# A change to a kernel

A Trainium2 kernel in raw Bass. Each change is traced through the code before it is run; then its result is given, and at the end why.

## The inputs

From the reference program:

~~~python
D_MODEL = 1024
BATCH = 1
SEQ = 1024
DEPTH = 1
MLA_HEADS = 8
MLA_NOPE = 64
MLA_ROPE = 32
MLA_V = 64
MLA_QK = MLA_NOPE + MLA_ROPE
MLA_Q_RANK = 256
MLA_KV_RANK = 128
RET_HEADS = 4
RET_DK = 64
RET_DV = 128
CHUNK = 128
Q_BLOCK = 128
D_FF = 4 * D_MODEL
ROPE_BASE = 10000.0
EPS = 1e-5
MLA_WIDTH = MLA_HEADS * MLA_V
RET_WIDTH = RET_HEADS * RET_DV
MIX_WIDTH = MLA_WIDTH + RET_WIDTH
ALPHA = (2.0 * DEPTH) ** 0.25
BETA = (8.0 * DEPTH) ** -0.25
IN_SPLITS = (MLA_Q_RANK, MLA_KV_RANK, MLA_ROPE,
             RET_HEADS * RET_DK, RET_HEADS * RET_DK, RET_WIDTH, RET_WIDTH)
IN_WIDTH = sum(IN_SPLITS)
IN_OFFSETS = tuple(int(v) for v in np.cumsum(IN_SPLITS)[:-1])
DEPTH_2 = 2
GRID_W = 64
CTX_LEN = 256
EPS_2 = 1e-6
A_WIDTH = D_MODEL // 2
A_CONV_W = 31
B_GROUPS = 4
B_WIDTH = D_MODEL // 2
B_GROUP_DIM = B_WIDTH // B_GROUPS
C_WIDTH = D_MODEL // 2
C_CONV_W = 3
HEAD_DIM = 64
N_Q_HEADS = (D_MODEL // 2) // HEAD_DIM
N_KV_HEADS = max(N_Q_HEADS // 4, 1)
WINDOW = 128
def setup_inputs(seed=0):
    out = dict(first_inputs(seed))
    for name, value in second_inputs(seed + 1).items():
        if name != "x":
            out[name + "_2"] = value
    return out
def setup_inputs(seed=0):
    import zlib
    import numpy as np
    out = dict(_drawn_inputs(seed))
    spreads = {}
    factors = {'ln_in_b': 2.671,
     'b_ada': 5.873,
     'mla_q_norm': 8.0,
     'w_uq': 7.744,
     'mla_kv_norm': 8.0,
     'ret_gn_g': 8.0,
     'ret_gn_b': 8.0,
     'ln1_b': 2.723,
     'ln2_b': 2.805,
     'ctx_2': 44.679,
     'c_ctx_2': 3.06,
     'e_norm_2': 8.0,
     'e_b_mod_2': 5.225,
     'e_a_conv_b_2': 8.0,
     'e_a_ln_g_2': 8.0,
     'e_a_ln_b_2': 8.0,
     'e_a_pw_b_2': 8.0,
     'o_norm_2': 7.707,
     'o_b_mod_2': 3.638,
     'o_sink_2': 8.0,
     'final_norm_2': 24.638}
    for name, (base, spread) in spreads.items():
        noise = np.random.default_rng([zlib.crc32(name.encode()), seed]).standard_normal(out[name].shape)
        drawn = base * np.exp(spread * noise) if base else spread * noise
        out[name] = __import__('jax').numpy.asarray(drawn.astype(out[name].dtype))
    for name, factor in factors.items():
        out[name] = (out[name] * factor).astype(out[name].dtype)
    return out
~~~

## The kernel

This version passes the check below. Parts that the changes do not touch are left out, as marked.

~~~python
from contextlib import ExitStack
import concourse.bass as bass
import numpy as np
from concourse import mybir
F32 = mybir.dt.float32
F32R = mybir.dt.float32r
BF16 = mybir.dt.bfloat16
I32 = mybir.dt.int32
ALU = mybir.AluOpType
ACT = mybir.ActivationFunctionType
AX = mybir.AxisListType
P = 128
D = 1024
KT = D // P
SEQ = 1024
CTX = 256
# ... lines 17 to 21 left out
N_Q, HEAD = 8, 64
GRID_W = 64
CONV_W = 31
# ... lines 25 to 105 left out
def build_program(nc, A, out):
    ctx = ExitStack()
    with ctx:
# ... lines 109 to 113 left out
        def S(name):
            mine = named.setdefault(current[0], {})
            if name not in mine:
                mine[name] = banks_of_signals[current[0] % 2][len(mine)]
            return mine[name]
# ... lines 119 to 124 left out
        X = at("X", [P, KT, SEQ], F32, 0)
# ... lines 126 to 136 left out
        MASKS = keep("MASKS", [P, 3 * P], BF16)
        V = keep("V", [P, N_VEC], F32)
# ... lines 139 to 144 left out
        KC = keep("KC", [P, CTX], F32)
# ... lines 146 to 150 left out
        ROW = {n: keep(n, [P, 8], F32) for n in ("NMX", "NB", "SUM", "RDEN", "ESINK")}
# ... lines 152 to 154 left out
        def Z(name, shape, dt, offset_kb):
            return at(name, shape, dt, z0 + int(offset_kb * kb))
# ... lines 157 to 159 left out
        G = [ctx.enter_context(nc.psum_tensor(f"G{s}", [P, 1024], F32)) for s in range(2)]
        M = [ctx.enter_context(nc.psum_tensor(f"M{s}", [P, 1024], F32)) for s in range(2)]
# ... lines 162 to 170 left out
        moved = whole("moved")
        def vec(name, i=0, n=1):
            return V[:, VEC[name] + i:VEC[name] + i + n]
        stages = []
        count = {"raw": 0, "unit": 0, "dma": 0}
        def stage(name, progs, raw=None, units=0, dmas=(), per_unit=1):
            n_raw = sum(2 * n for n, _ in raw or [])
            stages.append(dict(name=name, progs=progs, raw=raw or [], r0=count["raw"], u0=count["unit"],
                               units=units, per_unit=per_unit, dmas=list(dmas), dma_end=count["dma"] + 16 * len(dmas)))
            count["raw"] += n_raw
            count["unit"] += units
            count["dma"] += 16 * len(dmas)
        def info(name):
            return next(s for s in stages if s["name"] == name)
# ... lines 185 to 202 left out
        def gemm_unit(pe, s, u2, T, acts, order=range(KT), ready=None):
            hi, lo = acts
# ... lines 205 to 217 left out
        def lead_in(name, T, signal, tiles=range(KT), freed=None):
# ... lines 219 to 225 left out
        def gemm_pairs(pe, u0, n_pairs, T, acts, after=None, led=False):
# ... lines 227 to 274 left out
        def with_ada(sp, r0, n, unit, first):
            for j in range(n):
                r2 = r0 // 2 + 2 * (j // 2)
                load_unit(sp, r2, j % 2, unit(j), RAW[j % 2][:])
                c0 = (first + j) * P
                load_unit(sp, r2 + 1, j % 2, A["w_ada"][:, c0:c0 + P].rearrange("(k p) n -> p k n", p=P),
                          RAW[j % 2][:])
        def h_act(act, tag, ready, T, src, scale, shift, hh=None):
            for f in range(KT):
# ... lines 284 to 286 left out
                act.activation(T32[f % 2][:, :T], src(f), ACT.Identity, bias=shift(f),
                               scale=scale(f)).then_inc(S(tag + "_t32"), 1)
# ... lines 289 to 295 left out
        NT = SEQ // P
# ... lines 297 to 304 left out
        def start_dve(dve):
# ... lines 306 to 345 left out
            dve.tensor_tensor(MODA[:, 16:24], G[1][:, 0:8], vec("b_ada", 16, 8), ALU.add).then_inc(S("mod_in"), 1)
        def start_act(act):
            act.wait_ge(moved, info("start")["dma_end"])
            act.activation(CACT[:], vec("c", 0, 8), ACT.Silu).then_inc(S("c_act"), 1)
            act.activation(C2ACT[:].rearrange("p k c -> p (k c)"), vec("c2", 0, 16), ACT.Silu).then_inc(S("c_act"), 1)
            act.wait_ge(S("li_mv"), NT)
            act.activation(SD[:, 0:NT], MV[:, 0:NT, 1], ACT.Sqrt, bias=vec("eps1"), scale=1.0).then_inc(S("li_sd"), 1)
# ... lines 353 to 395 left out
        def win_dve(dve):
            u0 = info("win")["u0"]
            mod_begin(dve)
            for j, dst in enumerate(win_dst):
                ada_rows(dve, "win", j)
                unit_ready(dve, u0 + j)
                dve.tensor_copy(dst, G[j % 2][:]).then_inc(unit_freed[j % 2], 1)
# ... lines 403 to 408 left out
            dve.tensor_scalar(MODA[:, 32:40], MODA[:, 32:40], 1.0, 1.0 / ALPHA, ALU.add, ALU.mult).then_inc(S("one_plus"), 1)
# ... lines 410 to 431 left out
        def trig_dve(dve):
            dve.wait_ge(moved, info("trig")["dma_end"])
# ... lines 434 to 441 left out
            for q, (inv, sin, cos) in enumerate((("inv_ret", SINR, COSR), ("inv_mla", SINM, COSM))):
# ... lines 443 to 450 left out
                dve.tensor_scalar(cos[:], cos[:], -2.0, 1.0, ALU.mult, ALU.add).then_inc(S("tr_cos"), 1)
        def trig_act(act):
            for q, (sin, cos) in enumerate(((SINR, COSR), (SINM, COSM))):
                act.wait_ge(S("tr_ang"), q + 1)
                act.activation(sin[:], ANG[:], ACT.Sin).then_inc(S("tr_sin"), 1)
                act.activation(cos[:], ANG[:], ACT.Sin, scale=0.5).then_inc(S("tr_sin"), 1)
# ... lines 457 to 459 left out
        def swap_pe(pe, tag, i, tile, swap):
            if i >= 2:
                pe.wait_ge(S(tag + "_mul"), i - 1)
            for n in range(2):
                m = pe.matmul(M[i % 2][:, 512 * n:512 * n + 512], swap, tile[:, 512 * n:512 * n + 512],
                              start=True, stop=True)
            m.then_inc(S(tag + "_sw"), 1)
        def rope_dve(dve, tag, i, tile, cos, sin, tmp):
            dve.wait_ge(S(tag + "_sw"), i + 1)
            if i:
                dve.wait_ge(S(tag + "_rot"), 2 * i)
            dve.tensor_tensor(tmp, M[i % 2][:], sin, ALU.mult).then_inc(S(tag + "_mul"), 1)
            dve.tensor_tensor(tile, tile, cos, ALU.mult).then_inc(S(tag + "_rot"), 1)
            dve.wait_ge(S(tag + "_mul"), i + 1)
            dve.wait_ge(S(tag + "_rot"), 2 * i + 1)
            dve.tensor_tensor(tile, tile, tmp, ALU.add).then_inc(S(tag + "_rot"), 1)
# ... lines 476 to 485 left out
        def rpre_pe(pe):
            pe.wait_ge(moved, info("rpre")["dma_end"])
# ... lines 488 to 509 left out
        def rpre_act(act):
            for j in range(2):
                act.wait_ge(S("rk_tr"), j + 1)
                for hh in range(2):
                    act.activation(KZ[:, :, j * P + 64 * hh:j * P + 64 * hh + 64],
                                   M[j][:].rearrange("p (t n) -> p t n", n=P)[:, :, 64 * hh:64 * hh + 64],
                                   ACT.Copy, scale=vec("zeta", 2 * j + hh)).then_inc(S("kz"), 1)
# ... lines 517 to 553 left out
        def ret_dve(dve):
            for c in range(NT):
# ... lines 556 to 565 left out
                if c + 1 < NT:
                    for p in range(2):
# ... lines 568 to 570 left out
                        else:
                            dve.wait_ge(S("ret_state"), 2 * c)
                            dve.wait_ge(S("ret_o"), c)
                            dve.scalar_tensor_tensor(out=STATE[c % 2][:, p, :], in0=STATE[(c - 1) % 2][:, p, :],
                                                     scalar=vec("g_chunk", p), in1=kv, op0=ALU.mult,
                                                     op1=ALU.add).then_inc(S("ret_state"), 1)
# ... lines 577 to 585 left out
            dve.reciprocal(RS[:], SD[:]).then_inc(S("ret_rs"), 1)
# ... lines 587 to 593 left out
            for h in range(RET_HEADS):
# ... lines 595 to 597 left out
                dve.tensor_tensor(HL[:, 4 + h, :], RG[:, h, :], HH[:, 4 + h, :].bitcast(F32),
                                  ALU.subtract).then_inc(S("ret_lo"), 1)
        T32R = [Z(f"T32R{s}", [P, SEQ], F32, 80 + 4 * s) for s in range(2)]
        def ret_act(act):
# ... lines 602 to 607 left out
            act.activation(SD[:], MV[:, :, 1], ACT.Sqrt, bias=vec("eps1"), scale=1.0).then_inc(S("ret_sd"), 1)
            for h in range(RET_HEADS):
# ... lines 610 to 612 left out
                act.activation(T32R[h % 2][:], M[h % 2][:], ACT.Identity, bias=vec("gn_b", h),
                               scale=vec("gn_g", h)).then_inc(S("ret_t32"), 1)
                act.wait_ge(S("ret_gate"), h + 1)
                act.activation(HH[:, 4 + h, :], RG[:, h, :], ACT.Copy).then_inc(S("ret_hi"), 1)
# ... lines 617 to 638 left out
        def lat_act(act):
            for i, t in enumerate((QC[:, 0, :], QC[:, 1, :], KVC[:])):
                act.activation(LSQ[i][:], t, ACT.Square).then_inc(S("lat_sq"), 1)
            for i, n in enumerate((256, 128)):
                act.wait_ge(S("lat_ms"), i + 1)
                act.activation(LR[i][:], M[i][:], ACT.Sqrt, bias=vec("eps1"), scale=1.0 / n).then_inc(S("lat_sd"), 1)
        def lat_pe(pe):
# ... lines 646 to 652 left out
            pe.wait_ge(moved, info("lat")["dma_end"])
# ... lines 654 to 657 left out
        def lat_dve(dve):
            for i in range(2):
                dve.wait_ge(S("lat_sd"), i + 1)
                dve.reciprocal(LR[i][:], LR[i][:]).then_inc(S("lat_r"), 1)
# ... lines 662 to 670 left out
            for s in range(2):
                dve.tensor_tensor(KH[s][r, :], KR[r, :], LTMP[r, :], ALU.add).then_inc(S("lat_k"), 1)
        stage("lat", dict(act=lat_act, pe=lat_pe, dve=lat_dve), dmas=[(SWAPM[:], A["swap_mla"])])
        SCALE_M = MLA_QK ** -0.5
        causal, before = MASKS[:, P:2 * P], MASKS[:, 2 * P:3 * P]
        identb = MASKS[:, 0:P]
# ... lines 677 to 736 left out
        def mla_dve(dve):
            def pair(i):
                for s in range(2):
# ... lines 740 to 747 left out
                    dve.tensor_tensor(QH[s][r, :], QH[s][r, :], LTMP[r, :], ALU.add).then_inc(S("mla_rot"), 1)
# ... lines 749 to 751 left out
                        dve.tensor_reduce(ROW["NMX"][:, t:t + 1], G[t % 2][:, 0:(t + 1) * P], AX.X, ALU.max)\
# ... lines 753 to 755 left out
                        dve.tensor_scalar(ROW["NB"][:, t:t + 1], ROW["NMX"][:, t:t + 1], -SCALE_M, None, ALU.mult)\
                           .then_inc(S("mla_smax"), 1)
                    def tail(t):
# ... lines 759 to 762 left out
                        dve.reciprocal(ROW["RDEN"][:, t:t + 1], ROW["SUM"][:, t:t + 1]).then_inc(S("mla_rd"), 1)
                    def put(t):
                        need(dve, S("mla_pv"), h8 + (t + 1))
                        need(dve, S("mla_rd"), h8 + (t + 1))
                        dve.tensor_scalar(ATT[:, t, bass.ds(h * MLA_V, MLA_V)],
                                          M[1][:, 512 * (t % 2):512 * (t % 2) + MLA_V], ROW["RDEN"][:, t:t + 1],
                                          None, ALU.mult).then_inc(S("mla_att"), 1)
# ... lines 770 to 778 left out
        def mla_act(act):
            def pair(i):
                for s in range(2):
# ... lines 782 to 784 left out
                    act.activation(QH[s][0:MLA_QK, :], G[0][0:MLA_QK, :], ACT.Copy).then_inc(S("mla_qc"), 1)
                    need(act, S("mla_k"), h + 1)
                    act.activation(KH[s][0:NOPE, :], G[1][0:NOPE, :], ACT.Copy).then_inc(S("mla_kc"), 1)
# ... lines 788 to 790 left out
                    for t in range(NT):
# ... lines 792 to 794 left out
                        act.activation(PR[t % 2][:, 0:(t + 1) * P], G[t % 2][:, 0:(t + 1) * P], ACT.Exp,
                                       bias=ROW["NB"][:, t:t + 1], scale=SCALE_M,
                                       accum_out=ROW["SUM"][:, t:t + 1]).then_inc(S("mla_exp"), 1)
            turns(act, MLA_HEADS // 2, pair)
        def mla_sp(sp):
            def pair(i):
                for s in range(2):
# ... lines 802 to 805 left out
                    sp.dma_start(MWK[s][:], A["w_ukv"][:, bass.ds(h * P, P)]).then_inc(S(f"mla_w{s}"), 16)
            turns(sp, MLA_HEADS // 2, pair)
        stage("mla", dict(act=mla_act, pe=mla_pe, dve=mla_dve, sp_gated=mla_sp))
        def turn_stage(tag, att, tile0, gate=None, tmp=None):
# ... lines 810 to 817 left out
            def dve_(dve):
                for j in range(4):
# ... lines 820 to 829 left out
                    dve.tensor_tensor(HL[:, tile0 + j, :], tmp[j % 2][:], HH[:, tile0 + j, :].bitcast(F32),
                                      ALU.subtract).then_inc(S(tag + "_lo"), 1)
            def act_(act):
                for j in range(4):
                    act.wait_ge(S(tag + "_out"), j + 1)
                    act.activation(HH[:, tile0 + j, :], tmp[j % 2][:], ACT.Copy).then_inc(S(tag + "_hi"), 1)
            stage(tag, dict(act=act_, pe=pe_, dve=dve_))
        turn_stage("mturn", ATT, 0)
        def add_gated(dve, U, f, T, X_, gate):
            unit_ready(dve, U)
            dve.scalar_tensor_tensor(out=X_[:, f, :T], in0=G[U % 2][:, :T], scalar=gate, in1=X_[:, f, :T],
                                     op0=ALU.mult, op1=ALU.add).then_inc(unit_freed[U % 2], 1)
# ... lines 842 to 867 left out
        def ones_sum(pe, dst, T, tiles, ready=None, used=None):
# ... lines 869 to 879 left out
        def norm_stage(tag, X_, T, mean, eps, finish_dve, finish_act, n_tiles=KT, sq=NSQ, r=NR):
# ... lines 881 to 887 left out
            def dve_(dve):
                if mean:
                    dve.wait_ge(S(tag + "_mean"), 1)
                    for f in range(n_tiles):
                        dve.scalar_tensor_tensor(out=tiles[f], in0=M[0][:, :T], scalar=-1.0 / width, in1=tiles[f],
                                                 op0=ALU.mult, op1=ALU.add).then_inc(S(tag + "_c"), 1)
                dve.wait_ge(S(tag + "_sd"), 1)
                dve.reciprocal(r[:, :T], r[:, :T]).then_inc(S(tag + "_r"), 1)
# ... lines 896 to 909 left out
        def ln_finish(g, b, scale=None, shift=None):
            def dve_(dve, tag, r):
                for f in range(KT + 1):
# ... lines 913 to 915 left out
                    if f < KT and scale is not None:
                        dve.wait_ge(S(tag + "_g"), f + 1)
                        dve.tensor_scalar(X[:, f, :], X[:, f, :], vec(b, f), None, ALU.add).then_inc(S(tag + "_x"), 1)
# ... lines 919 to 947 left out
        def ff_mod_add(dve, c, q):
            if ff_mod(q):
                _, bias, dst, j = ff_mod(q)
# ... lines 951 to 969 left out
        def ff_act(act):
            u0 = info("ff")["u0"]
            with act.Fori(0, N_CHUNK) as c:
                for j in range(KT):
# ... lines 974 to 980 left out
                    act.activation(FH[:, j, :], T2[s][:], ACT.Copy).then_inc(S("ff_hi"), 1)
        def ff_dve(dve):
# ... lines 983 to 985 left out
            with dve.Fori(0, N_CHUNK) as c:
                for j in range(KT):
                    ff_mod_rows(dve, c, j)
                    dve.wait_ge(S("ff_hi"), c * 8 + (j + 1))
                    dve.tensor_tensor(FL[:, j, :], T2[j % 2][:], FH[:, j, :].bitcast(F32),
                                      ALU.subtract).then_inc(S("ff_lo"), 1)
                    ff_mod_add(dve, c, j)
                for f in range(KT):
# ... lines 994 to 997 left out
                    dve.scalar_tensor_tensor(out=X[:, f, :], in0=G[s][:], scalar=MODA[:, 40 + f:41 + f],
                                             in1=X[:, f, :], op0=ALU.mult, op1=ALU.add).then_inc(unit_freed[s], 1)
# ... lines 1000 to 1002 left out
            for l, (mod, gain) in enumerate(((MODE, "e_norm"), (MODO, "o_norm"))):
                for c in range(2):
                    dve.scalar_tensor_tensor(out=GS[:, l, :, c], in0=mod[:, 8:16, c], scalar=1.0,
                                             in1=vec(gain, 0, 8), op0=ALU.add, op1=ALU.mult).then_inc(S("gs"), 1)
        def ff_sp(sp, r0):
            with sp.Fori(0, N_CHUNK) as c:
                for q in range(2 * KT):
                    s, f = q % 2, q % KT
                    src = A["w_ff1"][:, bass.ds(c * D + f * P, P)] if q < KT else \
                        A["w_ff2"][bass.ds(c * D, D), f * P:(f + 1) * P]
                    load_unit(sp, ff_r2(c, q), s, src.rearrange("(k p) n -> p k n", p=P), RAW[s][:])
                    if ff_mod(q):
                        w, _, _, j = ff_mod(q)
# ... lines 1016 to 1035 left out
        def even_layer(tag, X_, T, c):
            rms_h(tag + "n", X_, T, 0, c)
            w = T + 2 * PAD
            U = Z(tag + "U", [P, 4, w], F32, 0)
            GA = Z(tag + "GA", [P, 4, T], F32, 17)
            VB = Z(tag + "VB", [P, 4, T], F32, 33)
            GB = Z(tag + "GB", [P, 4, T], F32, 49)
# ... lines 1043 to 1047 left out
            def conv(dve, a, b):
                for q in range(a, b):
                    j, k = divmod(q, CONV_W)
                    src, wk = U[:, j, k:k + T], V[:, VEC["conv_w"] + j * CONV_W + k:VEC["conv_w"] + j * CONV_W + k + 1]
# ... lines 1052 to 1059 left out
                    else:
                        dve.scalar_tensor_tensor(out=ACC[:], in0=src, scalar=wk, in1=ACC[:], op0=ALU.mult,
                                                 op1=ALU.add).then_inc(S(name + "_tap"), 1)
# ... lines 1063 to 1081 left out
            def in_act(act):
# ... lines 1083 to 1088 left out
                for j in range(12):
                    U_ = u0 + 8 + j
                    unit_ready(act, U_)
                    dst = (VB, GB, GA)[j // 4][:, j % 4, :]
# ... lines 1093 to 1111 left out
            def fo_pe(pe):
                pe.wait_ge(moved, info(fn)["dma_end"])
# ... lines 1114 to 1140 left out
            def fo_act(act):
                act.wait_ge(S(fn + "_pq"), 1)
                for q in range(2):
                    act.activation(PQ[:, :, q, :], M[q][:, 0:512].rearrange("p (g n) -> p g n", n=P), ACT.Copy,
                                   scale=float(T) ** -0.5).then_inc(S(fn + "_pqs"), 1)
# ... lines 1146 to 1148 left out
                for g in range(4):
                    if g >= 2:
                        act.wait_ge(S(fn + "_y"), 2 * (g - 1))
                    act.activation(EV[g % 2][:], banks[0][g], ACT.Copy).then_inc(S(fn + "_ev"), 1)
                    act.wait_ge(S(fn + "_gate"), g + 1)
                    act.activation(HH[:, 4 + g, :T], YB[:], ACT.Copy).then_inc(S(fn + "_hi"), 1)
            def fo_dve(dve):
# ... lines 1156 to 1164 left out
                for g in range(4):
# ... lines 1166 to 1168 left out
                    dve.tensor_tensor(YB[:, 0:half], banks[1][g], EV[g % 2][:], ALU.add).then_inc(S(fn + "_y"), 1)
                    dve.scalar_tensor_tensor(out=YB[:, half:T], in0=banks[1][g], scalar=-1.0, in1=EV[g % 2][:],
                                             op0=ALU.mult, op1=ALU.add).then_inc(S(fn + "_y"), 1)
# ... lines 1172 to 1174 left out
                    dve.tensor_tensor(HL[:, 4 + g, :T], YB[:], HH[:, 4 + g, :T].bitcast(F32),
                                      ALU.subtract).then_inc(S(fn + "_lo"), 1)
# ... lines 1177 to 1187 left out
            def ln_act(act, t_):
                for j in range(4):
                    act.wait_ge(S(t_ + "_xn"), j + 1)
                    act.activation(U[:, j, 0:T], U[:, j, 0:T], ACT.Silu, bias=vec("a_ln_b", j),
                                   scale=vec("a_ln_g", j)).then_inc(S(t_ + "_s"), 1)
# ... lines 1193 to 1209 left out
            def pw_dve(dve):
                r0 = info(pn)["r0"]
                for j in range(4):
                    dve.wait_ge(raw_used[j % 2], (r0 + j) // 2 + 1)
                    dve.scalar_tensor_tensor(out=GA[:, j, :], in0=G[j % 2][:, :T], scalar=vec("pw_b", j),
                                             in1=GA[:, j, :], op0=ALU.add, op1=ALU.mult).then_inc(S(pn + "_g"), 1)
                    dve.wait_ge(S(pn + "_hi"), j + 1)
                    dve.tensor_tensor(HL[:, j, :T], GA[:, j, :], HH[:, j, :T].bitcast(F32),
                                      ALU.subtract).then_inc(S(pn + "_lo"), 1)
            def pw_act(act):
                for j in range(4):
                    act.wait_ge(S(pn + "_g"), j + 1)
                    act.activation(HH[:, j, :T], GA[:, j, :], ACT.Copy).then_inc(S(pn + "_hi"), 1)
            def pw_sp(sp, r0):
                for j in range(4):
                    load_unit(sp, (r0 + j) // 2, j % 2,
                              A["e_a_pw_w"][:, j * P:(j + 1) * P].rearrange("(k p) n -> p k n", p=P),
                              RAW[j % 2][:, 0:4, :])
            stage(pn, dict(act=pw_act, pe=pw_pe, dve=pw_dve, sp_free=pw_sp), raw=[(2, None)])
            out_stage(tag + "out", A["e_w_out"], T, X_, lambda f: MODE[:, 16 + f, c:c + 1],
                      (pn + "_lo", range(4), (pn + "_g", 3)))
        XC = Z("XC", [P, KT, CTX], F32, 22)
        CT = Z("CT", [P, 2, D], F32, 0)
        def cin_pe(pe):
            pe.wait_ge(moved, info("cin")["dma_end"])
# ... lines 1235 to 1247 left out
        stage("cin", dict(pe=cin_pe, dve=cin_dve), dmas=[(CT[:, t, :], A["ctx"][t * P:(t + 1) * P, :]) for t in range(2)])
        O_Q, O_K, O_V, O_AG = 2048, 2560, 2688, 2816
        even_layer("c", XC, CTX, 1)
        rms_h("ckn", XC, CTX, 1, 1)
        CV = Z("CV", [P, CTX], F32, 0)
        def ckv_act(act):
            u0 = info("ckv")["u0"]
            for j, dst in enumerate((KC, CV)):
                unit_ready(act, u0 + j)
                act.activation(dst[:], G[j][:, 0:CTX], ACT.Copy).then_inc(unit_freed[j], 1)
            act.wait_ge(S("ckv_tr"), 1)
            act.activation(VC[:].rearrange("p a b -> p (a b)"), M[0][:, 0:CTX], ACT.Copy).then_inc(S("ckv_v"), 1)
        def ckv_pe(pe):
            u0 = info("ckv")["u0"]
            gemm_pairs(pe, u0, 1, CTX, (HH, HL), led=True)
# ... lines 1263 to 1266 left out
        stage("ckv", dict(lead=lead_in("ckv", CTX, "ckn_lo"), act=ckv_act, pe=ckv_pe), raw=[(1, cols(A["o_w_in"], O_K))], units=2)
        even_layer("e", X, SEQ, 0)
        rms_h("on", X, SEQ, 1, 0)
        SX = Z("SX", [P, 4, SEQ + 2], F32, 0)
        CB = Z("CB", [P, 4, SEQ], F32, 16.25)
        OQ = Z("OQ", [P, 4, SEQ], F32, 32.25)
        OK = Z("OK", [P, SEQ], F32, 48.25)
        OV = Z("OV", [P, SEQ], F32, 52.25)
        AG = Z("AG", [P, 4, SEQ], F32, 56.25)
        TG = Z("TG", [P, SEQ], F32, 72.25)
        odd_units = [("s", c0 + P * j) for j in range(4) for c0 in (512, 1024)] + \
            [("b", c0 + P * j) for j in range(4) for c0 in (1536, 0)] + \
            [("q", O_Q + HEAD * j) for j in range(4)] + [("k", O_K), ("v", O_V)] + \
            [("g", O_AG + P * j) for j in range(4)]
        def odd_unit(j):
            kind, c0 = odd_units[j]
            w = A["o_w_in"]
            return w[:, c0:c0 + P].rearrange("(k p) n -> p k n", p=P)
        def odd_act(act):
            u0 = info("odd")["u0"]
            for j in range(26):
# ... lines 1288 to 1291 left out
                if j < 16:
                    if j:
                        act.wait_ge(S("odd_p"), j // 2)
                    act.activation(TG[:], G[0][:], ACT.Copy if kind == "s" else ACT.Silu).then_inc(unit_freed[0], 1)
                elif j < 22:
                    dst = OQ[:, j - 16, :] if j < 20 else (OK, OV)[j - 20][:]
                    act.activation(dst, G[j % 2][:], ACT.Copy).then_inc(unit_freed[j % 2], 1)
                else:
                    act.activation(AG[:, j - 22, :], G[j % 2][:], ACT.Silu).then_inc(unit_freed[j % 2], 1)
        def odd_dve(dve):
            u0 = info("odd")["u0"]
            dve.memset(SX[:, :, 0:1], 0.0).then_inc(S("odd_z"), 1)
            dve.memset(SX[:, :, SEQ + 1:SEQ + 2], 0.0).then_inc(S("odd_z"), 1)
            for j in range(8):
                unit_ready(dve, u0 + 2 * j + 1)
                dve.wait_ge(unit_freed[0], u0 // 2 + j + 1)
                dst = SX[:, j, 1:SEQ + 1] if j < 4 else CB[:, j - 4, :]
                dve.tensor_tensor(dst, G[1][:], TG[:], ALU.mult).then_inc(S("odd_p"), 1)
                dve.wait_ge(S("odd_p"), j + 1)
                dve.sem_inc(unit_freed[1], 1)
        def odd_sp(sp, r0):
            for j in range(26):
                view = RAW[j % 2][:]
                kind, c0 = odd_units[j]
                if kind == "q":
                    sp.wait_ge(raw_used[j % 2], (r0 + j) // 2)
                    sp.dma_start(view[:, :, 0:HEAD], A["o_w_in"][:, c0:c0 + HEAD].rearrange("(k p) n -> p k n", p=P))\
                      .then_inc(q_half, 16)
                    sp.wait_ge(q_half, 16 * (j - 15))
                    c0 += 4 * HEAD
                    sp.dma_start(view[:, :, HEAD:P], A["o_w_in"][:, c0:c0 + HEAD].rearrange("(k p) n -> p k n", p=P))\
                      .then_inc(raw_loaded[j % 2], 16)
                else:
                    load_unit(sp, (r0 + j) // 2, j % 2, odd_unit(j), view)
        stage("odd", dict(lead=lead_in("odd", SEQ, "on_lo"), act=odd_act, dve=odd_dve,
                          pe=lambda pe: gemm_pairs(pe, info("odd")["u0"], 13, SEQ, (HH, HL), led=True),
                          sp_free=odd_sp), raw=[(13, None)], units=26)
# ... lines 1329 to 1347 stand in the diff
                if j >= 2:
                    dve.wait_ge(S("oc_lo"), j - 1)
                dve.tensor_scalar(y, SX[:, j, 0:SEQ], wk[0], None, ALU.mult).then_inc(S("oc_t"), 1)
                for k in (1, 2):
                    dve.wait_ge(S("oc_t"), 3 * j + k)
                    dve.scalar_tensor_tensor(out=y, in0=SX[:, j, k:k + SEQ], scalar=wk[k], in1=y, op0=ALU.mult,
                                             op1=ALU.add).then_inc(S("oc_t"), 1)
                dve.wait_ge(S("oc_t"), 3 * j + 3)
# ... lines 1356 to 1372 stand in the diff
            return list(range(max(n - 1, 0), min(n + 2, NT)))
# ... lines 1374 to 1393 stand in the diff
                pe.wait_ge(S("wa_exp"), i + 1)
                if i:
                    pe.wait_ge(S("wa_pt"), i)
                for b in range(nb):
                    m = pe.transpose(M[0][:, b * P:(b + 1) * P], WP[i % 2][:, b * P:(b + 1) * P], IDENT[:])
                m.then_inc(S("wa_tr"), 1)
            def values(i):
                n, h = steps[i]
# ... lines 1402 to 1413 stand in the diff
            for i in range(len(steps)):
                if i + 1 < len(steps):
                    scores(i + 1)
                if i:
# ... lines 1418 to 1479 stand in the diff
                  ("oturn_lo", range(4, KT)))
        OT = [Z(f"OUT{s}", [P, D], F32, 16 + 4 * s) for s in range(2)]
        def fin_dve(dve, tag, r):
            for f in range(KT):
                dve.scalar_tensor_tensor(out=X[:, f, :], in0=X[:, f, :], scalar=vec("final", f), in1=r[:],
                                         op0=ALU.mult, op1=ALU.mult).then_inc(S("fin_x"), 1)
        norm_stage("fin", X, SEQ, False, "eps2", fin_dve, lambda act, tag: None)
        def st_pe(pe):
            for t in range(NT):
                if t >= 2:
                    pe.wait_ge(S("st_o"), t - 1)
                for f in range(KT):
                    m = pe.transpose(M[t % 2][:, f * P:(f + 1) * P], X[:, f, t * P:(t + 1) * P], IDENT[:])
                m.then_inc(S("st_tr"), 1)
        def st_dve(dve):
            for t in range(NT):
                dve.wait_ge(S("st_tr"), t + 1)
                if t >= 2:
                    dve.wait_ge(S(f"stored{t % 2}"), 16 * (t // 2))
                dve.tensor_copy(OT[t % 2][:], M[t % 2][:]).then_inc(S("st_o"), 1)
        def st_act(act):
            for t in range(NT):
                act.wait_ge(S("st_o"), t + 1)
                act.dma_start(out[t * P:(t + 1) * P, :], OT[t % 2][:]).then_inc(S(f"stored{t % 2}"), 16)
            for s in range(2):
                act.wait_ge(S(f"stored{s}"), 16 * (NT // 2))
        stage("store", dict(act=st_act, pe=st_pe, dve=st_dve))
        block = ctx.enter_context(nc.Block())
        def gate(eng, n):
            for k in left:
                eng.wait_ge(left[k], n)
        def walk(eng, key):
            for n, st in enumerate(stages):
                current[0] = n
                if n:
                    gate(eng, n)
                    if key == "dve":
# ... lines 1517 to 1524 left out
        def _(sp):
            for n, st in enumerate(stages):
                current[0] = n
                if "sp_gated" in st["progs"]:
                    gate(sp, n)
                    st["progs"]["sp_gated"](sp)
                if "sp_free" in st["progs"]:
                    st["progs"]["sp_free"](sp, st["r0"])
                    continue
                r = st["r0"]
                for n_pairs, src in st["raw"]:
                    if n_pairs == 1:
                        for s in range(2):
                            load_unit(sp, r // 2, s, src(s, 0), RAW[s][:])
                    else:
                        def pair(i, r=r, src=src):
                            for s in range(2):
                                load_unit(sp, i + r // 2, s, src(s, i), RAW[s][:])
                        turns(sp, n_pairs, pair)
                    r += 2 * n_pairs
        @block.gpsimd
        def _(pool):
            for n, st in enumerate(stages):
                current[0] = n
                if st["dmas"]:
                    if n:
                        gate(pool, n)
                    for dst, src in st["dmas"]:
                        pool.dma_start(dst, src).then_inc(moved, 16)
# ... lines 1554 to 1558 left out
        def _(act):
            walk(act, "act")
        @block.vector
        def _(dve):
            walk(dve, "dve")
        @block.tensor
        def _(pe):
            walk(pe, "pe")
def kernel(**inputs):
# ... lines 1568 to 1574 left out
    two = np.stack([tiles(g["c_2"]), tiles(g["c_ctx_2"])], 2).reshape(P, 16)
    taps = lambda w: np.ascontiguousarray(w[0].reshape(w.shape[1], 4, P).transpose(2, 1, 0).reshape(P, -1))
    parts = {
        "c": tiles(g["c"]), "c2": two, "ln_in_g": tiles(g["ln_in_g"]), "ln_in_b": tiles(g["ln_in_b"]),
# ... lines 1579 to 1585 left out
        "sink": np.broadcast_to(g["o_sink_2"], (P, 8)), "zeta": const["cols"][:, 0:4],
# ... lines 1587 to 1610 left out
~~~

## The check

Each version is built for the chip and then run in the instruction-level simulator with its race detector on. The run must end, and the outputs must be finite and agree with the reference within bounds. A version can fail by a data race, a semaphore race, a deadlock, NaN or inf, wrong values, a read of memory that it has not written, or a refusal by the build. The simulator fills memory that was never written with NaN and refuses most reads of bytes that still belong to an earlier tile.

## Change 1, to the kernel above

~~~diff
--- before.py
+++ after.py
@@ -1329,19 +1329,31 @@
         WC, WS = Z("WC", [P, SEQ], F32, 96), Z("WS", [P, SEQ], F32, 100)
         OTMP = Z("OTMP", [P, SEQ], F32, 104)
         SWAPW = Z("SWAPW", [P, P], F32, 108)
-        WVT = Z("WVT", [P, NT, P], F32, 128)
+        WVT = Z("WVT", [P, NT, P], F32, 72.25)
         YC = [Z(f"YC{s}", [P, SEQ], F32, 132 + 4 * s) for s in range(2)]
+        QA = [Z(f"QA{h}", [P, SEQ], F32R, 4 * h) for h in range(N_Q)]
+        KH2 = [Z(f"KH2_{g}", [P, SEQ], F32R, 128 + 4 * g) for g in range(2)]
+        KL2 = [Z(f"KL2_{g}", [P, SEQ], F32R, 136 + 4 * g) for g in range(2)]
+        KCH2 = [Z(f"KCH2_{g}", [P, CTX], F32R, 76.25 + g) for g in range(2)]
+        KCL2 = [Z(f"KCL2_{g}", [P, CTX], F32R, 109 + g) for g in range(2)]
         def opre_pe(pe):
             pe.wait_ge(moved, info("opre")["dma_end"])
             for i in range(5):
-                swap_pe(pe, "or", i, OQ[:, i, :] if i < 4 else OK[:], SWAPW[:])
+                swap_pe(pe, "or", i, OQ[:, i - 1, :] if i else OK[:], SWAPW[:])
             pe.wait_ge(S("or_mul"), 4)
             for t in range(NT):
                 m = pe.transpose(M[1][:, t * P:(t + 1) * P], OV[:, t * P:(t + 1) * P], IDENT[:])
             m.then_inc(S("ov_tr"), 1)
+            for s in range(2):
+                pe.wait_ge(S(f"oj_moved{s}"), 32 * 4)
+            pe.wait_ge(S("oj_last"), 8 * 16)
+        def split_parts(j):
+            if j == 0:
+                return OK[:], KH2[0], KL2[0][:]
+            if j == 1:
+                return KC[:], KCH2[0], KCL2[0][:]
+            return OQ[:, j - 2, :], QA[j - 2], OQ[:, j - 2, :].bitcast(F32R)
         def opre_dve(dve):
-            for i in range(5):
-                rope_dve(dve, "or", i, OQ[:, i, :] if i < 4 else OK[:], WC[:], WS[:], OTMP[:])
             for j in range(4):
                 y = YC[j % 2][:]
                 wk = [V[:, VEC["c_conv"] + 3 * j + k:VEC["c_conv"] + 3 * j + k + 1] for k in range(3)]
@@ -1356,17 +1368,64 @@
                 dve.tensor_tensor(y, y, CB[:, j, :], ALU.mult).then_inc(S("oc_y"), 1)
                 dve.wait_ge(S("oc_hi"), j + 1)
                 dve.tensor_tensor(HL[:, j, :], y, HH[:, j, :].bitcast(F32), ALU.subtract).then_inc(S("oc_lo"), 1)
+            dve.wait_ge(S("oc_lo"), 4)
+            def low(j):
+                src, hi, lo = split_parts(j)
+                dve.wait_ge(S("oj_hi"), j + 1)
+                dve.tensor_tensor(lo, src, hi[:].bitcast(F32), ALU.subtract).then_inc(S("oj_lo"), 1)
+            rope_dve(dve, "or", 0, OK[:], WC[:], WS[:], OTMP[:])
+            for j in range(4):
+                rope_dve(dve, "or", j + 1, OQ[:, j, :], WC[:], WS[:], OTMP[:])
+                for q in ((0, 1) if j == 0 else (j + 1,)):
+                    low(q)
+            low(5)
         def opre_act(act):
             act.wait_ge(S("ov_tr"), 1)
             act.activation(WVT[:].rearrange("p t n -> p (t n)"), M[1][:], ACT.Copy).then_inc(S("ov_out"), 1)
             for j in range(4):
                 act.wait_ge(S("oc_y"), j + 1)
                 act.activation(HH[:, j, :], YC[j % 2][:], ACT.Copy).then_inc(S("oc_hi"), 1)
-        stage("opre", dict(act=opre_act, pe=opre_pe, dve=opre_dve),
+            act.wait_ge(S("oc_lo"), 4)
+            for j in range(6):
+                src, hi, _ = split_parts(j)
+                act.wait_ge(S("or_rot"), 2 if j < 2 else 2 * j)
+                act.activation(hi[:], src, ACT.Copy).then_inc(S("oj_hi"), 1)
+        def opre_sp(sp):
+            low, high = slice(0, 64), slice(64, P)
+            def move(dst, dst_rows, src, src_rows, signal):
+                sp.dma_start(dst[dst_rows, :].bitcast(F32), src[src_rows, :].bitcast(F32)).then_inc(signal, 16)
+            def out_of(j):
+                sp.wait_ge(S("oj_lo"), j + 1)
+                moved_j = S(f"oj_moved{j % 2}")
+                if j < 2:
+                    for two in ((KH2, KL2), (KCH2, KCL2))[j]:
+                        move(two[1], high, two[0], high, moved_j)
+                        move(two[1], low, two[0], high, moved_j)
+                else:
+                    move(QA[j + 2], high, QA[j - 2], high, moved_j)
+                    move(QA[j + 2], low, OQ[:, j - 2, :], high, moved_j)
+            def into(j):
+                n = 64 + 32 * (j // 2) if j >= 2 else 64
+                sp.wait_ge(S(f"oj_moved{j % 2}"), n)
+                if j < 2:
+                    for two in ((KH2, KL2), (KCH2, KCL2))[j]:
+                        move(two[0], high, two[0], low, S("oj_last"))
+                else:
+                    move(QA[j - 2], high, OQ[:, j - 2, :], low, S("oj_last"))
+            out_of(0)
+            for j in range(1, 6):
+                out_of(j)
+                into(j - 1)
+            into(5)
+        stage("opre", dict(act=opre_act, pe=opre_pe, dve=opre_dve, sp_gated=opre_sp),
               dmas=[(WC[:], A["cos_win"]), (WS[:], A["sin_win"]), (SWAPW[:], A["swap_win"])])
-        WATT = Z("WATT", [P, NT, 512], F32, 0)
-        WP = [Z(f"WP{s}", [P, 640], F32, 16.25 + 2.5 * s) for s in range(2)]
-        WPT = [Z(f"WPT{s}", [P, 640], F32, 21.25 + 2.5 * s) for s in range(2)]
+        WATT = Z("WATT", [P, NT, 512], F32, 32.25)
+        WP = [Z(f"WP{s}", [P, 640], F32, 96 + 2.5 * s) for s in range(2)]
+        WPT = [Z(f"WPT{s}", [P, 640], F32, 101 + 2.5 * s) for s in range(2)]
+        WNEG, WSUM, WSINK, WRDEN = [Z(n, [P, 2, N_Q], F32, 106 + 0.0625 * i)
+                                    for i, n in enumerate(("WNEG", "WSUM", "WSINK", "WRDEN"))]
+        WMAX = Z("WMAX", [P, 2, N_Q], F32, 106.25)
+        NSINK = Z("NSINK", [P, N_Q], F32, 106.3125)
         SCALE_W = HEAD ** -0.5
         steps = [(n, h) for n in range(NT) for h in range(N_Q)]
         def span(n):
@@ -1374,20 +1433,23 @@
         def wa_pe(pe):
             def scores(i):
                 n, h = steps[i]
-                g, j = divmod(h, 4)
-                r = slice(64 * g, 64 * g + 64)
-                q = OQ[r, j, n * P:(n + 1) * P]
+                g = h // 4
+                q = QA[h][:, n * P:(n + 1) * P]
                 blocks = span(n)
                 a = 512 - P * len(blocks)
+                keys = slice(blocks[0] * P, (blocks[-1] + 1) * P)
                 ps = G[i % 2]
                 if i >= 2:
                     pe.wait_ge(S("wa_exp"), i - 1)
-                pe.matmul(ps[:, a:512], q, OK[r, blocks[0] * P:(blocks[-1] + 1) * P], start=True, stop=False)
+                pe.matmul(ps[:, a:512], q, KH2[g][:, keys], start=True, stop=False)
+                pe.matmul(ps[:, a:512], q, KL2[g][:, keys], start=False, stop=False)
+                pe.matmul(ps[:, 512:768], q, KCH2[g][:], start=True, stop=False)
+                pe.matmul(ps[:, 512:768], q, KCL2[g][:], start=False, stop=True)
                 if n > 0:
-                    pe.matmul(ps[:, a:a + P], identb, before, start=False, stop=(n == NT - 1))
+                    m = pe.matmul(ps[:, a:a + P], identb, before, start=False, stop=(n == NT - 1))
                 if n < NT - 1:
-                    pe.matmul(ps[:, 512 - P:512], identb, causal, start=False, stop=True)
-                pe.matmul(ps[:, 512:768], q, KC[r, :], start=True, stop=True).then_inc(S("wa_sc"), 1)
+                    m = pe.matmul(ps[:, 512 - P:512], identb, causal, start=False, stop=True)
+                m.then_inc(S("wa_sc"), 1)
             def turn(i):
                 n, h = steps[i]
                 nb = len(span(n)) + 2
@@ -1402,12 +1464,13 @@
                 g = h // 4
                 blocks = span(n)
                 pe.wait_ge(S("wa_pt"), i + 1)
-                if i >= 2:
-                    pe.wait_ge(S("wa_att"), i - 1)
+                if h == 0 and n >= 2:
+                    pe.wait_ge(S("wa_att"), n - 1)
+                c0 = 512 * (n % 2) + h * HEAD
                 for b in range(len(blocks) + 2):
                     v = WVT[:, blocks[b], 64 * g:64 * g + 64] if b < len(blocks) else \
                         VC[:, b - len(blocks), 64 * g:64 * g + 64]
-                    m = pe.matmul(M[1][:, 512 * (i % 2):512 * (i % 2) + 64], WPT[i % 2][:, b * P:(b + 1) * P], v,
+                    m = pe.matmul(M[1][:, c0:c0 + HEAD], WPT[i % 2][:, b * P:(b + 1) * P], v,
                                   start=(b == 0), stop=(b == len(blocks) + 1))
                 m.then_inc(S("wa_pv"), 1)
             scores(0)
@@ -1418,62 +1481,63 @@
                     values(i - 1)
                 turn(i)
             values(len(steps) - 1)
-        NMX, NB, SUM, RDEN, ESINK = (ROW[n] for n in ("NMX", "NB", "SUM", "RDEN", "ESINK"))
         def wa_dve(dve):
+            dve.tensor_scalar(NSINK[:], vec("sink", 0, N_Q), -1.0, None, ALU.mult).then_inc(S("wa_nsink"), 1)
+            dve.wait_ge(S("wa_nsink"), 1)
             def smax(i):
                 n, h = steps[i]
                 a = 512 - P * len(span(n))
-                c = i % 8
+                x, neg = WMAX[:, n % 2, h:h + 1], WNEG[:, n % 2, h:h + 1]
                 dve.wait_ge(S("wa_sc"), i + 1)
-                if i >= 8:
-                    dve.wait_ge(S("wa_es"), i - 7)
-                dve.tensor_reduce(NMX[:, c:c + 1], G[i % 2][:, a:768], AX.X, ALU.max).then_inc(S("wa_mx"), 1)
-                dve.wait_ge(S("wa_mx"), 2 * i + 1)
-                dve.tensor_scalar(NMX[:, c:c + 1], NMX[:, c:c + 1], SCALE_W, vec("sink", h), ALU.mult, ALU.max)\
-                   .then_inc(S("wa_mx"), 1)
-                dve.wait_ge(S("wa_mx"), 2 * i + 2)
-                dve.tensor_scalar(NB[:, c:c + 1], NMX[:, c:c + 1], -1.0, None, ALU.mult).then_inc(S("wa_nb"), 1)
+                dve.tensor_reduce(x, G[i % 2][:, a:768], AX.X, ALU.max).then_inc(S("wa_mx"), 1)
+                dve.wait_ge(S("wa_mx"), i + 1)
+                dve.tensor_scalar(neg, x, -SCALE_W, NSINK[:, h:h + 1], ALU.mult, ALU.min).then_inc(S("wa_neg"), 1)
+                if h == N_Q - 1:
+                    dve.wait_ge(S("wa_neg"), i + 1)
+                    dve.tensor_tensor(WSINK[:, n % 2, :], WNEG[:, n % 2, :], NSINK[:], ALU.subtract)\
+                       .then_inc(S("wa_sink"), 1)
             def tail(i):
                 n, h = steps[i]
                 w = (len(span(n)) + 2) * P
-                c = i % 8
                 dve.wait_ge(S("wa_tr"), i + 1)
                 if i >= 2:
                     dve.wait_ge(S("wa_pv"), i - 1)
                 dve.tensor_copy(WPT[i % 2][:, 0:w], M[0][:, 0:w]).then_inc(S("wa_pt"), 1)
-                dve.wait_ge(S("wa_es"), i + 1)
-                dve.tensor_tensor(SUM[:, c:c + 1], SUM[:, c:c + 1], ESINK[:, c:c + 1], ALU.add).then_inc(S("wa_den"), 1)
-                dve.wait_ge(S("wa_den"), 2 * i + 1)
-                dve.reciprocal(RDEN[:, c:c + 1], SUM[:, c:c + 1]).then_inc(S("wa_den"), 1)
-            def put(i):
-                n, h = steps[i]
-                c = i % 8
-                dve.wait_ge(S("wa_pv"), i + 1)
-                dve.wait_ge(S("wa_den"), 2 * i + 2)
-                dve.tensor_scalar(WATT[:, n, h * HEAD:(h + 1) * HEAD], M[1][:, 512 * (i % 2):512 * (i % 2) + 64],
-                                  RDEN[:, c:c + 1], None, ALU.mult).then_inc(S("wa_att"), 1)
+            def put(n):
+                dve.wait_ge(S("wa_es"), n + 1)
+                dve.tensor_tensor(WRDEN[:, n % 2, :], WSUM[:, n % 2, :], WSINK[:, n % 2, :], ALU.add)\
+                   .then_inc(S("wa_den"), 1)
+                dve.wait_ge(S("wa_den"), 2 * n + 1)
+                dve.reciprocal(WRDEN[:, n % 2, :], WRDEN[:, n % 2, :]).then_inc(S("wa_den"), 1)
+                dve.wait_ge(S("wa_den"), 2 * n + 2)
+                dve.wait_ge(S("wa_pv"), N_Q * (n + 1))
+                dve.tensor_tensor(WATT[:, n, :].rearrange("p (h d) -> p h d", d=HEAD),
+                                  M[1][:, 512 * (n % 2):512 * (n % 2) + 512].rearrange("p (h d) -> p h d", d=HEAD),
+                                  WRDEN[:, n % 2, :].unsqueeze(2).broadcast_to([P, N_Q, HEAD]), ALU.mult)\
+                   .then_inc(S("wa_att"), 1)
             smax(0)
             for i in range(len(steps)):
+                n, h = steps[i]
                 if i + 1 < len(steps):
                     smax(i + 1)
-                if i:
-                    put(i - 1)
                 tail(i)
-            put(len(steps) - 1)
+                if n and h == 1:
+                    put(n - 1)
+            put(NT - 1)
         def wa_act(act):
             for i in range(len(steps)):
                 n, h = steps[i]
                 w = (len(span(n)) + 2) * P
-                c = i % 8
-                act.wait_ge(S("wa_nb"), i + 1)
+                act.wait_ge(S("wa_neg"), i + 1)
                 if i >= 2:
                     act.wait_ge(S("wa_tr"), i - 1)
-                if i >= 8:
-                    act.wait_ge(S("wa_den"), 2 * (i - 7))
-                act.activation(WP[i % 2][:, 0:w], G[i % 2][:, 768 - w:768], ACT.Exp, bias=NB[:, c:c + 1],
-                               scale=SCALE_W, accum_out=SUM[:, c:c + 1]).then_inc(S("wa_exp"), 1)
-                act.activation(ESINK[:, c:c + 1], vec("sink", h), ACT.Exp, bias=NB[:, c:c + 1],
-                               scale=1.0).then_inc(S("wa_es"), 1)
+                if h == 0 and n >= 2:
+                    act.wait_ge(S("wa_att"), n - 1)
+                act.activation(WP[i % 2][:, 0:w], G[i % 2][:, 768 - w:768], ACT.Exp, bias=WNEG[:, n % 2, h:h + 1],
+                               scale=SCALE_W, accum_out=WSUM[:, n % 2, h:h + 1]).then_inc(S("wa_exp"), 1)
+                if h == N_Q - 1:
+                    act.wait_ge(S("wa_sink"), n + 1)
+                    act.activation(WSINK[:, n % 2, :], WSINK[:, n % 2, :], ACT.Exp).then_inc(S("wa_es"), 1)
         stage("wa", dict(act=wa_act, pe=wa_pe, dve=wa_dve))
         turn_stage("oturn", WATT, 4, gate=AG, tmp=[Z(f"OT{s}", [P, SEQ], F32, 16.25 + 4 * s) for s in range(2)])
         out_stage("oout", A["o_w_out"], SEQ, X, lambda f: MODO[:, 16 + f, 0:1],
~~~

### Trace

1. The hunks, in order.
   - Tiles: `WVT` goes to 72.25 KB. New tiles are `QA[0..7]` at 0–32, `KH2` at 128–136, `KL2` at 136–144, `KCH2` at 76.25–78.25 and `KCL2` at 109–111.
   - `opre_pe`: the swap order becomes OK, then OQ 0..3. End waits on `oj_moved0/1` and `oj_last` are added.
   - `opre_dve`: the five `rope_dve` calls leave the front. After the convolution loop come a wait on `oc_lo`, the ropes, and `low(j)`.
   - `opre_act`: a wait on `oc_lo` and six high-part copies are appended.
   - `opre_sp` is new: DMAs among the split tiles, registered as `sp_gated`.
   - Stage `wa`: `WATT`, `WP`, `WPT` move. Small tiles replace the `ROW` ones. Scores use high and low key halves over 128 rows. The softmax denominator and the output scaling are done once per query block.

2. Tile overlaps. `QA` covers `SX` (0–16.03) and `CB` (16.25–32.25), which the convolution reads. `KH2[1]` and `KL2[0]` cover `YC` at 132–140. Could a write of these come before the last convolution read? ACT reaches its high copies only past `act.wait_ge(S("oc_lo"), 4)`, DVE writes lows only past `dve.wait_ge(S("oc_lo"), 4)`, and every DMA follows an `oj_lo` increment. The fourth `oc_lo` comes after the last use of `SX`, `CB` and `YC`. `WVT` lies over `TG`, whose readers belong to the earlier stage `odd`. These overlaps close.

3. DMA counts. On `oj_moved0`, j=0 issues four DMAs (64), j=2 two (32), j=4 two (32): 128. On `oj_moved1`, j=1, 3, 5 give the same 128. `32 * 4` is 128. `into(j)` waits for 64, 64, 96, 96, 128, 128. When `into(2)` waits for 96, `out_of(4)` has not been issued, since it stands one loop trip later, so no later DMA can fill the count. This matters because the Trainium skill's DMA page warns that shared counts from two DMAs in flight can be met early. `oj_last` gets 2+2+1+1+1+1 = 8 increments of 16, which is 128 = `8 * 16`. The counts agree.

4. The reordered DVE program is run against its neighbours. DVE now opens with the convolution at j=0: `oc_t` goes through 1, 2, 3, then the multiply raises `oc_y` to 1, then `dve.wait_ge(S("oc_hi"), j + 1)` asks for `oc_hi` ≥ 1. Who raises it, and what must that engine pass first?
   - ACT raises it in `act.activation(HH[:, j, :], YC[j % 2][:], ACT.Copy).then_inc(S("oc_hi"), 1)`.
   - Before that loop stands the unchanged pair `act.wait_ge(S("ov_tr"), 1)` and the copy into `WVT`. So `oc_hi` stays 0 until `ov_tr` is 1.

5. `ov_tr` is raised once, by PE, after the eight transposes into `M[1]`. In front of them stand five `swap_pe` calls and `pe.wait_ge(S("or_mul"), 4)`.
   - Trip i=0 writes `M[0]`, `or_sw` = 1. Trip i=1 writes `M[1]`, `or_sw` = 2. Neither waits.
   - Trip i=2 executes `pe.wait_ge(S(tag + "_mul"), i - 1)`, that is `or_mul` ≥ 1.
   - PE stops there with `or_mul` = 0.

6. Could anything else raise `or_mul`? The name arises from tag "or" plus "_mul", and its only increment is the first `tensor_tensor` of `rope_dve`. In the old order those calls ran before the convolution, so `or_mul` reached 5 and `ov_tr` reached 1 before DVE first needed `oc_hi`. In the new order `rope_dve(dve, "or", 0, ...)` stands after the whole j loop and after `dve.wait_ge(S("oc_lo"), 4)`. DVE runs its stream in program order, and a wait blocks what follows on that queue. The first `or_mul` therefore comes after `oc_hi` ≥ 4.

7. The cycle, with values: DVE waits for `oc_hi` ≥ 1 (value 0), which needs ACT. ACT waits for `ov_tr` ≥ 1 (value 0), which needs PE. PE waits for `or_mul` ≥ 1 (value 0), which needs DVE. SP, in `out_of(0)`, waits for `oj_lo` ≥ 1, which DVE raises still later. GpSimd only loads `WC`, `WS`, `SWAPW` and supplies none of these signals. Is a line of `opre_dve` or `opre_act` hidden that could break the ring? The diff and the printed lines between its hunks cover both functions completely, so none is.

8. Could stale semaphore values let a wait through? `S` gives each name of a stage its own entry in the bank for that stage's parity. The DVE lines in `walk` after the gate are left out, so the clearing is not visible. The passing code's count-from-one waits on the same scheme depend on zeroed banks, so a leftover value cannot be relied on.

9. The rest of stage `wa`, briefly. Scores columns `a:512` lie in one 2 KiB bank and `512:768` in the next, so the second `start=True` clears only its own bank. The last mask matmul carries `wa_sc` and completes after the context matmuls, since the TensorE page states that matmuls complete in program order. `M[1]` takes eight heads of 64 columns, 512 per bank, alternating by `n % 2`; values for n ≥ 2 wait for `wa_att` ≥ n−1. Heads in one bank are finished one after another on disjoint columns, so clearing the written bits leaves earlier data intact. `put(n - 1)` at h=1 waits for `wa_es` = n, raised by ACT at h=7 of block n−1 after `wa_sink`, which `smax` supplied earlier. No second ring appears there.

10. Build legality. `QA`, `KH2`, `KL2` are written by ACT and DVE as F32R, and the moves bitcast both sides to F32, so no cast is asked of an SP DMA. Operands in PSUM are one per DVE instruction. The tiles of change 1 end at 144 KB within Z; whether the total fits cannot be formed from the visible lines. Nothing visible points to a refusal.

11. Weighing: the ring of steps 4–7 holds on every schedule and sits at the start of `opre`, before any of the new split copies, moves or attention code can run. The forecast is that DVE, ACT and PE will wait on each other without end in `opre`.

Verdict before the run: it deadlocks (chance of passing: 2 in 100).

### Result

The version deadlocked.

~~~text
DeadlockException: Deadlock detected!
simulate(): machine quiescent with 57 timeline(s) still parked — deadlock:
  core 0 I-11866: parked on SemWait { wait: SyncWait { sync_type: semaphore, id: 153, ant_name: Some("stage_signal_1_13"), wait_mode: sem_ge_imm, wait_value: Some(1), wait_reg: None }, receive_overhead_ns: 29 }
  core 0 I-1747: parked on SemWait { wait: SyncWait { sync_type: semaphore, id: 180, ant_name: Some("raw_loaded0"), wait_mode: sem_ge_imm, wait_value: Some(2112), wait_reg: None }, receive_overhead_ns: 8 }
  core 0 I-2853: parked on SemWait { wait: SyncWait { sync_type: semaphore, id: 144, ant_name: Some("stage_signal_1_4"), wait_mode: sem_ge_imm, wait_value: Some(1), wait_reg: None }, receive_overhead_ns: 8 }
[cut]
~~~

## Trying a fix

Steps 4 to 7 found this ring: DVE, ACT and PE each wait for a count of 1. In the cut message, `stage_signal_1_4` and `stage_signal_1_13`, both parked at 1, are likely ACT on `ov_tr` and PE on `or_mul`. The `WVT` copy must follow the high copies, which `low` needs between ropes.

~~~diff
--- before.py
+++ after.py
@@ -1348,4 +1348,5 @@
                 pe.wait_ge(S(f"oj_moved{s}"), 32 * 4)
             pe.wait_ge(S("oj_last"), 8 * 16)
+            pe.wait_ge(S("ov_out"), 1)
         def split_parts(j):
             if j == 0:
@@ -1381,6 +1382,4 @@
             low(5)
         def opre_act(act):
-            act.wait_ge(S("ov_tr"), 1)
-            act.activation(WVT[:].rearrange("p t n -> p (t n)"), M[1][:], ACT.Copy).then_inc(S("ov_out"), 1)
             for j in range(4):
                 act.wait_ge(S("oc_y"), j + 1)
@@ -1391,4 +1390,6 @@
                 act.wait_ge(S("or_rot"), 2 if j < 2 else 2 * j)
                 act.activation(hi[:], src, ACT.Copy).then_inc(S("oj_hi"), 1)
+            act.wait_ge(S("ov_tr"), 1)
+            act.activation(WVT[:].rearrange("p t n -> p (t n)"), M[1][:], ACT.Copy).then_inc(S("ov_out"), 1)
         def opre_sp(sp):
             low, high = slice(0, 64), slice(64, P)
~~~

ACT now serves `oc_hi` without PE, so DVE reaches the ropes. Ropes and high copies alternate without needing `ov_tr`; then PE transposes and ACT fills `WVT`. The new wait on `ov_out` orders PE's later use of `M[1]` and `WVT`, and nothing ACT needs stands behind it. Signal names and counts stay unchanged. The remaining risk is hidden tile placement, or a fault in the split copies or stage `wa` that the early deadlock concealed; a pass is more likely. Chance of passing: 85 in 100.

The patched version passed the check.

The pass confirms that serving `oc_hi` before the `ov_tr` wait opens the ring, and that it hid no second fault the check finds; the patched version was not run on a chip. The patch cures the fault. "must follow the high copies" is too strong: the first three suffice, or PE could transpose before the swaps, if the first swap into `M[1]` then waits for `ov_out`. The added `ov_out` wait was not tested alone.

## Why change 1 failed

The rule is the code's: a wait can end only if its producer does not stand, in another engine's program order, behind a wait that needs, directly or through further engines, something the first engine does only after its own wait. In the original kernel `rope_dve` ran first on DVE, so `or_mul` did not depend on `oc_hi`. A chip would hang too (not run): the Trainium skill's page on debugging hangs lists unsatisfiable semaphore waits as a usual cause.

The trace in hindsight. Steps 4 to 7 decided it, with the ring and its values right.

Step 6 claims more than the code ensures where it says "`ov_tr` reached 1 before DVE first needed `oc_hi`". In the old order only `or_mul` was sure to come first; nothing ordered `ov_tr` before DVE's wait, and DVE could simply wait there for it.

Step 10 is false in "`QA`, `KH2`, `KL2` are written by ACT and DVE". ACT writes `QA[0..3]` and `KH2[0]`, DVE writes `KL2[0]`, and DMAs alone fill `QA[4..7]`, `KH2[1]` and `KL2[1]`; DMAs also overwrite the high rows of `QA[0..3]`, `KH2[0]` and `KL2[0]`.

Step 8 rested on left-out lines of `walk`; the deadlock settles that no leftover value released the ring. The patched version's pass settles the build and space doubts of step 10.

To carry over. When a block of one engine's program is moved behind another block, list each semaphore the moved block raises and check that no wait now in front of it depends, through the other engines' program order, on that signal.
